# A change to a kernel

A Trainium2 kernel in raw Bass. Each change is traced through the code before it is run; then its result is given, and at the end why.

## The inputs

From the reference program:

~~~python
D_MODEL = 1024
BATCH = 1
SEQ = 512
DEPTH = 1
SSD_HEADDIM = 64
SSD_HEADS = 24
SSD_INNER = SSD_HEADS * SSD_HEADDIM
SSD_GROUPS = 4
SSD_STATE = 128
SSD_CONV = 5
SSD_CHUNK = 128
SSD_BC = 2 * SSD_GROUPS * SSD_STATE
XBC_DIM = SSD_INNER + SSD_BC
S5_GROUP = 16
S5_WIDTH = 768
S5_GROUPS = S5_WIDTH // S5_GROUP
S5_STATE = 64
N_BRANCHES = 2
IN_COLS = SSD_INNER + XBC_DIM + 2 * SSD_HEADS + S5_WIDTH + N_BRANCHES * D_MODEL
SPLITS = (SSD_INNER, SSD_INNER + XBC_DIM, SSD_INNER + XBC_DIM + 2 * SSD_HEADS,
          SSD_INNER + XBC_DIM + 2 * SSD_HEADS + S5_WIDTH)
N_EXPERTS = 16
EXPERT_FF = 2816
CAPACITY_FACTOR = 2
DEEPNORM_ALPHA = (2.0 * DEPTH) ** 0.25
DEEPNORM_BETA = (8.0 * DEPTH) ** -0.25
LN_EPS = 1e-5
RMS_EPS = 1e-5
F32 = jnp.float32
kernel_name = "hybrid_ssd_s5_ec_moe_deepnorm"
~~~

The reference program's inputs, by name, type and shape:

~~~text
x: float32 [1, 512, 1024]
w_in: float32 [1, 1024, 6960]
conv_w: float32 [1, 5, 2560]
conv_b: float32 [1, 2560]
ssd_a_log_f: float32 [1, 24]
ssd_a_log_b: float32 [1, 24]
ssd_dt_bias_f: float32 [1, 24]
ssd_dt_bias_b: float32 [1, 24]
ssd_d: float32 [1, 24]
ssd_norm_g: float32 [1, 1536]
w_out_ssd: float32 [1, 1536, 1024]
s5_a_re_f: float32 [1, 48, 64]
s5_a_im_f: float32 [1, 48, 64]
s5_log_step_f: float32 [1, 48]
s5_a_re_b: float32 [1, 48, 64]
s5_a_im_b: float32 [1, 48, 64]
s5_log_step_b: float32 [1, 48]
s5_b_re: float32 [1, 48, 64, 16]
s5_b_im: float32 [1, 48, 64, 16]
s5_c_re: float32 [1, 48, 16, 64]
s5_c_im: float32 [1, 48, 16, 64]
s5_d: float32 [1, 768]
w_glu_a: float32 [1, 768, 1024]
w_glu_b: float32 [1, 768, 1024]
w_o: float32 [1, 1024, 1024]
ln1_g: float32 [1, 1024]
ln1_b: float32 [1, 1024]
w_router: float32 [1, 1024, 16]
w_e1: float32 [1, 16, 1024, 2816]
w_e3: float32 [1, 16, 1024, 2816]
w_e2: float32 [1, 16, 2816, 1024]
ln2_g: float32 [1, 1024]
ln2_b: float32 [1, 1024]
~~~

## The kernel

This version passes the check below. Parts that the changes do not touch are left out, as marked.

~~~python
from contextlib import ExitStack
import numpy as np
import concourse.bass as bass
from concourse import mybir
F32 = mybir.dt.float32
ALU = mybir.AluOpType
ACT = mybir.ActivationFunctionType
AX = mybir.AxisListType
P = 128
D_MODEL, SEQ = 1024, 512
KT = D_MODEL // P
TT = SEQ // P
HEADS, HEADDIM, GROUPS = 24, 64, 4
HG = HEADS // GROUPS
# ... lines 15 to 21 left out
T = 4
NC = SEQ // T
PARAMS = 24
QB = 4
# ... lines 26 to 28 left out
COL_DT = COL_XBC + XBC
COL_U = COL_DT + 2 * HEADS
COL_GA = COL_U + S5_W
COL_GB = COL_GA + D_MODEL
# ... lines 33 to 43 stand in the diff
TWO_PI = 2 * np.pi
PI_1 = 6.28125
PI_2 = float(np.float32(np.floor((TWO_PI - PI_1) * 2 ** 22) / 2 ** 22))
PI_3 = float(np.float32(TWO_PI - PI_1 - PI_2))
ROUND = 12582912.0
PI_LIM = 3.1415925
class Space:
    def __init__(self, arena, at, end):
        self.arena, self.at, self.end = arena, at, end
    def take(self, *shape, parts=P):
        n = int(np.prod(shape))
        v = self.arena[0:parts, self.at:self.at + n]
        self.at += n
        assert self.at <= self.end, (self.at, self.end)
        if len(shape) > 1:
            names = "abcdef"[:len(shape)]
            v = v.rearrange(f"p ({' '.join(names)}) -> p {' '.join(names)}", **dict(zip(names, shape)))
        return v
class Steps:
    def __init__(self, eng, sem):
        self.eng, self.sem, self.n = eng, sem, 0
    def done(self, ins):
        ins.then_inc(self.sem, 1)
        self.n += 1
        return ins
    def wait(self):
        self.eng.wait_ge(self.sem, self.n)
    def link(self, ins):
        self.done(ins)
# ... lines 73 to 80 left out
def weight_slices():
    s = [("w_in", 0, KT, COL_U + P * U_SLICES[i], P * (U_SLICES[i + 1] - U_SLICES[i])) for i in range(3)]
    s += [("w_in", 0, KT, COL_DT, 2 * HEADS)]
    s += [("w_in", 0, KT, c0 + 512 * n, 512) for n in range(2) for c0 in (COL_GA, COL_GB)]
    s += [("w_in", 0, KT, COL_XBC + 512 * i, 512) for i in range(XBC // 512)]
    s += [("w_in", 0, KT, COL_Z + GI * g, GI) for g in range(GROUPS)]
    for n in range(2):
        s += [("glu_b", 0, 6, 512 * n, 512), ("glu_a", 0, 6, 512 * n, 512),
# ... lines 89 to 96 stand in the diff
        if u in aside:
            places.append(aside[u])
            behind.append(None)
            continue
        if at + n > end:
            at = start
        places.append(at)
        at += n
        behind.append(max([v for v in range(u) if places[v] < at and places[v] + sizes[v] > places[u]], default=None))
# ... lines 106 to 114 stand in the diff
    GATES = 4 * TT
    EARLY = 2
    FILLS = GATES + 4
    fills_before = [EARLY + 3 * q for q in range(NQ)] + [FILLS]
    fill_bank = lambda t: (4, 7)[(t - EARLY) % 3 % 2]
    FIRST_MIX = FIRST_Z + GROUPS
    NW = 2
# ... lines 122 to 126 left out
    cum_dram = nc.dram_tensor("cumulative_scratch", (2, TT * HEADS, P), F32, kind="Internal").ap()
    toep_dram = nc.dram_tensor("toeplitz_scratch", (S5_W, (2 * T - 1) * S5_K), F32, kind="Internal").ap()
    with ExitStack() as ctx:
        WORDS = 57040
        arena = ctx.enter_context(nc.sbuf_tensor("arena", [P, WORDS], F32))
        ps = ctx.enter_context(nc.psum_tensor("ps", [P, 8, 512], F32))
        def sem(name):
            return ctx.enter_context(nc.semaphore(name))
        C = Space(arena, 0, 2440)
        ident, eps_col = C.take(P), C.take(1)
        late_at = C.at
        m_le, m_gt, m_ge, m_lt, ones = (C.take(P) for _ in range(5))
        cum = arena[:, C.at - 3 * P:C.at - 3 * P + 2 * TT * HEADS].rearrange("p (d c h) -> p d c h", d=2, c=TT)
# ... lines 140 to 146 left out
        C0 = C.at
        W0 = WORDS - NW * KT * 512
        wring = Space(arena, W0, WORDS).take(NW, KT, 512)
        R = Space(arena, C0, W0)
        xT = R.take(KT, SEQ)
        router_words = 2 * KT * EXPERTS + 2 * EXPERTS
        top = W0 - router_words - S5_W // P * SEQ - INNER // P * SEQ
        H = Space(arena, top, W0)
        yT = H.take(INNER // P, SEQ)
        s5_end = H.at
        ysT = H.take(S5_W // P, SEQ)
        w_r, logit_rows = H.take(2, KT, EXPERTS), H.take(2, EXPERTS)
        uT = ysT
        S = Space(arena, R.at, s5_end)
        x_nat = S.take(TT, D_MODEL)
# ... lines 162 to 182 left out
        E = Space(arena, S.at, s5_end)
# ... lines 184 to 195 left out
        S = Space(arena, R.at, top)
# ... lines 197 to 201 left out
        ty5 = Space(arena, S.at - TT * GI, top).take(S5_W // P, SEQ)
# ... lines 203 to 206 left out
        S2 = Space(arena, S.at, top)
# ... lines 208 to 210 left out
        S = Space(arena, S.at, top)
        dmat, emat, gmat = S.take(2, HG, P), S.take(HG, P), S.take(2, HG, P)
        S = Space(arena, S2.at - 4 * SEQ, top)
# ... lines 214 to 217 left out
        S = Space(arena, late_at, top)
        small_at = S.at
        mix = S.take(TT, D_MODEL)
        mixT = S.take(2, KT, P)
        mix_end = S.at
        aside_at = S.at
        x_res = S.take(TT, D_MODEL)
        lnrow = S.take(2, D_MODEL)
        h = S.take(TT, D_MODEL)
        stats, mv = S.take(2, 6), S.take(TT, 4)
        hT = S.take(KT, P)
        ring_at = S.at
# ... lines 230 to 235 left out
        S = Space(arena, ring_at + 11640, top)
# ... lines 237 to 244 left out
        S = Space(arena, ring_at - TT * D_MODEL - 2 * 6 - TT * 4 - KT * P, ring_at)
# ... lines 246 to 260 left out
            return buf[:, 2 * r:2 * r + 2, HALF * q:HALF * q + HALF]
        quarters = ((1, 1), (0, 0), (0, 1), (1, 0))
        quarter_product = (P7, P2, P3, P4)
        def x_bank(c, j):
# ... lines 265 to 271 stand in the diff
        S3 = Space(arena, S.at, small_at + D_MODEL)
        selgT = Space(arena, S.at, small_at + D_MODEL).take(TT, P)
        logit, ex_t = S3.take(TT, EXPERTS), S3.take(TT, EXPERTS)
        sm = S3.take(3, TT)
        top64 = S3.take(2, CAP, parts=EXPERTS)
        threshold = S3.take(1, parts=EXPERTS)
        work = S3.take(2 * P, parts=EXPERTS)
        ones_l, m_le_l = S3.take(P), S3.take(P)
        above = S3.take(EXPERTS)
# ... lines 281 to 295 stand in the diff
        v_ready w_ready rot_angle rot_sin rot_ready gate_ps gate_copied g_stored sg_loaded bd_ready in_ready
        toep_ps toep_copied toep_built toep_stored toep_loaded wT_ps wT_copied F_ps par_ready conv_tap sel_built
        tab_ready X_ready y5_ps y5_copied y5_stored yT5_loaded ysT_ready terms_ready quarter_sums one_copied dve_step act_step
        pool_step m_cleared maps_cleared xbc_ps xbc_raw conv_done silu_done nat_ps nat_copied z_ps z_silu
        xw_ready st_ps carried cb_ps diff_min segm_exp diff_ready cum_stored dmat_ready bc_ready g_ready yd_ps gate_ready rms_sqrt
        yn_ready yt_ps yt_copied mix_ps mix_sig mix_read glu_done mix_ready mixT_ps mixT_copied wo_ps wo_read
# ... lines 302 to 331 stand in the diff
            for c in range(TT):
                sp.dma_start(x_nat[:, c], A["x"][0][P * c:P * c + P]).then_inc(x_loaded[c], 16)
            def released(i):
# ... lines 335 to 350 left out
            def slices(i0, i1):
                for i in range(i0, i1):
                    name, k0, nk, c0, w = SL[i]
                    if i >= NW:
                        sp.wait_ge(*released(i - NW))
                    src = w_rows[name].rearrange("(k p) n -> p k n", p=P)[:, k0:k0 + nk, c0:c0 + w]
                    sp.dma_start(wring[:, i % NW, 0:nk, 0:w], src).then_inc(slice_loaded[i % NW], 16)
            def toeplitz_blocks(q):
# ... lines 359 to 362 left out
                for b in range(2):
                    for t in range(T):
                        r0 = b * T * S5_K + t * S5_K
                        src = toep_dram.rearrange("(g b j) w -> b j g w", b=2, j=S5_K)[
                            b, :, QB * q:QB * q + QB, (T - 1 - t) * S5_K:(2 * T - 1 - t) * S5_K]
                        sp.dma_start(M[r0:r0 + S5_K, QB * q:QB * q + QB, b * T * S5_K:(b + 1) * T * S5_K], src).then_inc(s.toep_loaded, 16)
            def y_to_dram(q):
                sp.wait_ge(s.y5_copied, q + 1)
                for b in range(2):
                    for t in range(T):
                        r0 = b * T * S5_K + t * S5_K
                        dst = y_dram.rearrange("(g b k) t c -> b t k g c", b=2, k=S5_K)[b, t, :, QB * q:QB * q + QB, :]
                        sp.dma_start(dst, y5[r0:r0 + S5_K].rearrange("p (g c) -> p g c", g=QB)).then_inc(s.y5_stored, 16)
# ... lines 376 to 378 left out
            for b in range(2):
                for t in range(T):
                    r0 = b * T * S5_K + t * S5_K
                    sp.dma_start(U[r0:r0 + S5_K], u_dram.rearrange("(g b j) s c -> b s j g c", b=2, j=S5_K)[b, t]).then_inc(s.u_loaded, 16)
# ... lines 383 to 397 left out
            for i in range(GROUPS * TT):
# ... lines 399 to 401 left out
                rows = cum_dram[:, HEADS * c + HG * g:HEADS * c + HG * g + HG, :].rearrange("d h q -> d (h q)")
                sp.dma_start(cum_rows[:, i % 2].rearrange("p d h q -> p d (h q)"), rows.partition_broadcast(P)).then_inc(cum_loaded[i % 2], 16)
# ... lines 404 to 417 left out
            sp.dma_start(x_res, A["x"][0].rearrange("(t p) d -> p t d", p=P)).then_inc(s.xres_loaded, 16)
            sp.wait_ge(s.mix_ready, TT + 3)
            for i, name in enumerate(("ln1_g", "ln1_b")):
# ... lines 421 to 461 stand in the diff
            sp.wait_ge(s.out_stored, 16 * TT)
        def state_maps(eng, n, tmp, q):
            if q >= 1:
# ... lines 465 to 467 left out
            for d in range(2):
# ... lines 469 to 472 left out
                for t, (x, y) in enumerate(((p_re, b_re), (p_im, b_im), (p_re, b_im), (p_im, b_re))):
# ... lines 474 to 476 left out
                ins = eng.tensor_tensor(o[1], tmp[2], tmp[3], ALU.add)
                if d == 0:
                    n.link(ins)
                else:
                    ins.then_inc(s.w_ready, 1)
                    eng.wait_ge(s.w_ready, q + 1)
                    n.wait()
        @block.gpsimd
        def _(pool):
# ... lines 486 to 488 left out
            for m, step, op in ((ident, 1, ALU.is_equal), (m_le, 1, ALU.is_ge), (m_gt, -1, ALU.is_gt), (m_ge, -1, ALU.is_ge), (m_lt, 1, ALU.is_gt)):
# ... lines 490 to 498 left out
            def rotated(out, x, y, ready=None):
# ... lines 500 to 510 left out
                ins = pool.tensor_tensor(out[1], out[1], t[1], ALU.add)
                if ready is None:
                    n.link(ins)
                else:
                    ins.then_inc(ready, 1)
                    n.wait()
            def powers(table, level0):
# ... lines 518 to 521 left out
                while m < size:
                    k = level0 + m.bit_length() - 1
                    turn = [last(rot[:, r, k].rearrange("p d g -> p (d g)"), m) for r in range(2)]
                    rotated([table[:, r, :, m:2 * m] for r in range(2)], [table[:, r, :, 0:m] for r in range(2)], turn)
# ... lines 526 to 536 left out
            pool.tensor_tensor(w_r[:, 0], w_r[:, 0], last(ln1_cols[:, 0], EXPERTS), ALU.mult).then_inc(s.wr_scaled, 1)
# ... lines 538 to 603 left out
        def _(act):
            n = Steps(act, s.act_step)
            def f(out, in_, func, **kw):
                return act.activation(out, in_, func, **kw)
# ... lines 608 to 618 left out
            r0 = 0
            for name, rows in (("ssd_norm_g", INNER // P), ("ln1_g", KT), ("ln1_b", KT)):
                act.dma_start(vec_b[r0:r0 + rows], A[name][0].rearrange("(t p) -> t p", p=P)).then_inc(s.params_loaded, 16)
# ... lines 622 to 637 left out
            for c in range(S5_W // P):
                act.wait_ge(s.u_ps, c + 1)
                f(uT[:, c, :].rearrange("p (s c) -> p c s", s=T), ps[:, c % 2, :].rearrange("p (c s) -> p c s", s=T),
                  ACT.Copy).then_inc(s.u_copied, 1)
# ... lines 642 to 682 left out
            def first_channels(t, bank):
                act.wait_ge(s.gate_ps, t + 1)
                f(xraw0[:, t - GATES, 2:2 + SEQ], ps[:, bank, :], ACT.Copy).then_inc(s.gate_copied, 1)
            def toeplitz_copied(q):
# ... lines 687 to 689 left out
                f(toep_raw, ps[0:2 * S5_K, 4, :], ACT.Copy).then_inc(s.toep_copied, 1)
# ... lines 691 to 707 left out
            f(y5[0:TT * H, 0:2 * P], ps[0:TT * H, 3, 0:2 * P], ACT.Copy).then_inc(s.seg_exp, 1)
# ... lines 709 to 717 left out
            for q in range(NQ):
                toeplitz_copied(q)
                for j in range(QB):
# ... lines 721 to 724 left out
                    f(wT[:, i % 2].rearrange("p a b -> p (a b)"), ps[:, 5 + i % 2, :], ACT.Copy).then_inc(s.wT_copied, 1)
# ... lines 726 to 748 left out
            for b in range(1, XBC // 512 + 1):
                for j in range(4):
                    i = 4 * b + j
                    if i < 20:
# ... lines 753 to 758 left out
                        f(xraw[:, j, 2:2 + SEQ], ps[:, 5 + j if i < 6 else i % 2, :], ACT.Copy).then_inc(s.xbc_raw, 1)
                if b == 1:
                    conv_gates(0)
                for j in range(4):
                    i = 4 * (b - 1) + j
                    if i < 16:
                        act.wait_ge(s.nat_ps, i + 1)
                        src = ps[:, 2 + i % 2, :].rearrange("p (c w) -> p c w", c=TT)
                        dst = xs[:, :, P * i:P * i + P] if i < 12 else bn[:, :, P * (i - 12):P * (i - 11)]
                        f(dst, src, ACT.Copy).then_inc(s.nat_copied, 1)
# ... lines 769 to 820 left out
            def first_product_copied(m):
# ... lines 822 to 824 left out
                f(one, product(m, P1), ACT.Copy).then_inc(s.one_copied, 1)
# ... lines 826 to 829 left out
            for i, x in enumerate(quarter_product):
# ... lines 831 to 834 left out
            def mix_transposed(c):
                for j in range(2):
# ... lines 837 to 839 left out
                    f(mixT[:, c % 2, 4 * j:4 * j + 4, :].rearrange("p a b -> p (a b)"), ps[:, 2 * j, :], ACT.Copy).then_inc(s.mixT_copied, 1)
# ... lines 841 to 843 left out
            def x_transposed(c):
                for j in range(2):
# ... lines 846 to 848 left out
                    f(hT[:, 4 * j:4 * j + 4, :].rearrange("p a b -> p (a b)"), ps[:, x_bank(c, j), :], ACT.Copy).then_inc(s.hT_copied, 1)
# ... lines 850 to 864 left out
            def token_columns(p):
                for j in range(2):
                    act.wait_ge(s.xin_ps, KT + 2 * p + j - 1)
                    f(xin[:, 4 * j:4 * j + 4, :].rearrange("p a b -> p (a b)"), ps[:, j, :], ACT.Copy).then_inc(s.xin_copied, 1)
            def first_token_columns():
# ... lines 870 to 903 stand in the diff
                if c < TT - 1:
                    act.wait_ge(s.ln2_rows, 2 * c + 2)
                    act.wait_ge(s.ln2_scale, c + 1)
                    f(acc[:, c, :], acc[:, c, :], ACT.Copy, scale=mv[:, c, 3:4]).then_inc(s.ln2_scaled, 1)
        @block.tensor
        def _(pe):
            def mm(out, lhsT, rhs, a, z):
                return pe.matmul(out, lhsT, rhs, start=a, stop=z)
# ... lines 912 to 918 left out
            for i in range(2 * TT):
                c, j = divmod(i, 2)
                pe.wait_ge(x_loaded[c], 16)
                if i >= 2:
                    pe.wait_ge(s.xT_copied, i - 1)
                for k in range(4):
                    r = pe.transpose(ps[:, i % 2, P * k:P * k + P], x_nat[:, c, P * (4 * j + k):P * (4 * j + k + 1)], ident)
                r.then_inc(s.xT_ps, 1)
            def parameters_transposed():
                pe.wait_ge(s.params_loaded, 16 * PARAMS)
                pe.wait_ge(s.ls_filled, 1)
                for r in range(2):
                    for q in range(GP // 8):
                        pe.transpose(ps[:, 2 + r, P * q:P * q + P], c_nat[:, q, r, :], ident)
                for i in range(6):
                    pe.transpose(ps[:, 4, GP * i:GP * i + GP], par_raw[:, i, :], ident[0:GP, 0:GP])
                pe.transpose(ps[:, 4, 144:264], vec_a, ident[0:120, 0:120])
                pe.transpose(ps[:, 4, 264:292], vec_b, ident[0:28, 0:28])
                pe.transpose(ps[0:2 * S5_K, 4, 292:316], vec_d, ident[0:GP, 0:GP]).then_inc(s.vec_ps, 1)
            pe.wait_ge(s.xT_copied, KT)
            for i in range(S5_W // P):
# ... lines 940 to 945 left out
                for k in range(KT):
                    r = mm(ps[:, i % 2, :], w[:, k, P * (i - i0):P * (i - i0) + P], xT[:, k, :], k == 0, k == KT - 1)
                r.then_inc(s.u_ps, 1)
            w = slice_wait()
            for c in range(TT):
                for k in range(KT):
                    r = mm(ps[:, 5, 48 * c:48 * c + 48], xT[:, k, P * c:P * c + P], w[:, k, 0:48], k == 0, k == KT - 1)
            r.then_inc(s.dt_ps, 1)
            gate_w = [None]
            def gate(t, bank):
# ... lines 956 to 958 left out
                for k in range(KT):
                    r = mm(ps[:, bank, :], xT[:, k, P * c:P * c + P], gate_w[0][:, k, :], k == 0, k == KT - 1)
                r.then_inc(s.gate_ps, 1)
            def first_channels(t, bank):
# ... lines 963 to 965 left out
                for k in range(KT):
                    r = mm(ps[:, bank, :], gate_w[0][:, k, P * j:P * j + P], xT[:, k, :], k == 0, k == KT - 1)
# ... lines 968 to 972 left out
            for k in range(KT):
                r = mm(ps[:, 7, 0:2 * EXPERTS].rearrange("p (r e) -> p r e", r=2), ones, w_r[:, :, k, :], k == 0, k == KT - 1)
# ... lines 975 to 979 left out
            mm(ps[:, 6, 0:8 * H].rearrange("p (c h) -> p c h", c=TT), ones, da, True, True).then_inc(s.seg_ps, 1)
            def toeplitz(q):
# ... lines 982 to 986 left out
                for d in range(2):
                    i0 = 0 if d == 0 else S5_K
                    for g in range(QB):
                        at = (d * QB + g) * 64
                        for r in range(2):
                            ins = mm(ps[0:32, 4, at:at + 64], bpad[:, g, d, r, :], vc[:, q % 2, g, d, r, i0:i0 + 64], r == 0, r == 1)
                ins.then_inc(s.toep_ps, 1)
# ... lines 994 to 1046 left out
            for b in range(1, XBC // 512 + 1):
# ... lines 1048 to 1059 left out
                for j in range(4):
                    i = 4 * (b - 1) + j
                    if i < 16:
# ... lines 1063 to 1065 left out
                        src = xc[:, j, :] if i < 12 else bT[:, i - 12, :]
# ... lines 1067 to 1076 left out
            def added_states(g, j):
                for d, c in ((0, j), (1, TT - 1 - j)):
# ... lines 1079 to 1082 left out
                    mm(ps[:, state_bank[d], 0:GI], bn[:, c, P * g:P * g + P], xw[:, d, :], True, True).then_inc(s.st_ps, 1)
            def scores(i):
# ... lines 1085 to 1092 left out
                mm(ps[:, 4, 0:P], bT[:, g, q], cT[:, g, q], True, True).then_inc(s.cb_ps, 1)
# ... lines 1094 to 1171 left out
            for i in range(GROUPS * TT):
# ... lines 1173 to 1184 left out
                else:
                    if c == TT - 2:
                        pe.wait_ge(s.ysT_ready, S5_W // P)
                        mix_w.append(slice_wait())
# ... lines 1189 to 1199 left out
            def mix_transposed(c):
# ... lines 1201 to 1205 left out
                for j in range(2):
                    for k in range(4):
                        kk = 4 * j + k
                        r = pe.transpose(ps[:, 2 * j, P * k:P * k + P], mix[:, c, P * kk:P * kk + P], ident)
                    r.then_inc(s.mixT_ps, 1)
            def out_product(c, between, late):
# ... lines 1212 to 1216 left out
                for j in range(2):
                    if c == 0:
                        w_o.append(slice_wait())
                    for k in range(KT):
                        r = mm(ps[:, o_bank[c % 2][j], :], mixT[:, c % 2, k, :], w_o[j][:, k, :], k == 0, k == KT - 1)
                        if c and j and k == 3:
                            late(c - 1)
# ... lines 1224 to 1226 left out
            def x_transposed(c, j):
# ... lines 1228 to 1232 left out
                for k in range(4):
                    kk = 4 * j + k
                    r = pe.transpose(ps[:, x_bank(c, j), P * k:P * k + P], x_res[:, c, P * kk:P * kk + P], ident)
                r.then_inc(s.hT_ps, 1)
            def router(c):
                for k in range(KT):
                    if k % 4 == 0:
                        pe.wait_ge(s.hT_copied, 2 * c + k // 4 + 1)
                    r = mm(ps[:, 5, EXPERTS * c:EXPERTS * c + EXPERTS], hT[:, k, :], w_r[:, 0, k, :], k == 0, k == KT - 1)
                r.then_inc(s.logit_ps, 1)
            def affinities_transposed(c):
# ... lines 1244 to 1246 left out
                pe.transpose(ps[0:EXPERTS, 2, P * c:P * c + P], aff[:, c, :], ident).then_inc(s.affT_ps, 1)
# ... lines 1248 to 1266 left out
            pe.transpose(ps[:, 5, 0:EXPERTS], threshold.to_broadcast([EXPERTS, P]), ident[0:EXPERTS, 0:EXPERTS]).then_inc(s.threshold_ps, 1)
            pe.wait_ge(s.late_consts, 2)
            pe.wait_ge(s.over_ready, 2)
            counts = ps[:, 3, 0:TT * 2 * EXPERTS].rearrange("p (c o e) -> p c o e", c=TT, o=2)
            mm(counts, m_le_l, over, True, False)
            for c in range(1, TT):
# ... lines 1273 to 1356 stand in the diff
            def sums_so_far(c):
                for j in range(2):
                    mm(ps[:, 2 * c + j, :], ident, acc[:, c, 512 * j:512 * j + 512], True, False)
            pe.wait_ge(s.sel_built, 1)
            pe.wait_ge(s.h_ready, TT)
# ... lines 1362 to 1387 stand in the diff
                for j in range(2):
                    mm(ps[:, 2 * c + j, :], selgT[:, c, :], ye[:, 512 * j:512 * j + 512], False, True).then_inc(s.sc_ps, 1)
        @block.vector
        def _(dve):
            n = Steps(dve, s.dve_step)
            tt, ts, stt = dve.tensor_tensor, dve.tensor_scalar, dve.scalar_tensor_tensor
            def reduce_phase(out, x, k, tmp, ready=None):
# ... lines 1395 to 1400 left out
                if ready is None:
# ... lines 1402 to 1412 left out
            def maps(q):
# ... lines 1414 to 1420 left out
                for d in range(2):
# ... lines 1422 to 1425 left out
                    for t, (x, y) in enumerate(((p_re, c_re), (p_im, c_im), (p_re, c_im), (p_im, c_re))):
# ... lines 1427 to 1429 left out
                    ins = stt(out[:, :, d, 1, :], tv[2].rearrange("p g i k -> p g (i k)"), -1.0,
                               tv[3].rearrange("p g i k -> p g (i k)"), ALU.mult, ALU.subtract)
                    if d == 0:
                        n.link(ins)
                    else:
                        ins.then_inc(s.v_ready, 1)
# ... lines 1436 to 1454 left out
            n.done(tt(eye2, ident[0:32, 0:16], ident[0:32, 16:32], ALU.add))
# ... lines 1456 to 1721 left out
            def taken(m, i):
                if m % 3 == 0:
                    return
                hf, o = m // 3, quarter(mix[:, :, 512 * (m // 3):512 * (m // 3) + 512], *quarters[i])
                y = product(m, quarter_product[i])
                if m % 3 == 1:
                    dve.wait_ge(s.mix_sig, TT if not hf else TT + i + 1)
                    tt(o, y, quarter(sg_u, *quarters[i]), ALU.mult).then_inc(s.mix_read, 1)
                    dve.wait_ge(s.mix_read, 2 * TT * hf + i + 1)
                    tt(o, o, quarter(sg[:, hf, 1], *quarters[i]), ALU.mult).then_inc(s.glu_done, 1)
                else:
                    if hf or i:
                        dve.wait_ge(s.mix_ready, TT * hf + i)
                    t = tmix.rearrange("p (t w) -> p t w", t=2)
                    tt(t, y, quarter(sg[:, hf, 0], *quarters[i]), ALU.mult).then_inc(s.mix_read, 1)
                    dve.wait_ge(s.mix_read, TT * (2 * hf + 1) + i + 1)
                    dve.wait_ge(s.glu_done, TT * hf + i + 1)
# ... lines 1739 to 1783 left out
            def logits(c):
                lg = logit[:, c, :]
                dve.wait_ge(s.logit_ps, c + 1)
                n.link(stt(lg, logit_rows[:, 0, :], mv[:, c, 0:1], ps[:, 5, EXPERTS * c:EXPERTS * c + EXPERTS], ALU.mult, ALU.subtract))
# ... lines 1788 to 1793 left out
            def greatest(i):
                dve.wait_ge(s.affT_ps, 2 * i + 2)
                src = ps[0:EXPERTS, 2, 256 * i:256 * i + 256]
                for r in range(CAP // 8):
                    best = top64[:, i, 8 * r:8 * r + 8]
                    n.link(dve.max(best, src))
                    if r + 1 < CAP // 8:
                        n.link(dve.match_replace(work, best, src, -1.0))
                        src = work
# ... lines 1803 to 1833 left out
            limit = first(ps[:, 5, 0:EXPERTS], TT)
# ... lines 1835 to 1842 left out
            counts = ps[:, 3, 0:TT * 2 * EXPERTS].rearrange("p (c o e) -> p c o e", c=TT, o=2)
# ... lines 1844 to 1846 left out
            def selection(p):
                numbers = slot_no.unsqueeze(1).unsqueeze(1).to_broadcast([P, TT, 2, CAP])
                if p >= 1:
                    dve.wait_ge(s.xin_ps, KT + 2 * p - 2)
                    dve.wait_ge(s.selT_ps, p)
# ... lines 1852 to 1863 stand in the diff
                    o = acc[:, c, 512 * j:512 * j + 512]
                    dve.wait_ge(s.sc_ps, 2 * TT * p + k + 1)
                    if p:
                        r = tt(o, o, ps[:, 6 + k % 2, :], ALU.add)
                    else:
# ... lines 1869 to 1883 stand in the diff
                    dve.wait_ge(s.sc_ps, 2 * TT * (PAIRS - 1) + 2 * c + j + 1)
                    n.done(dve.bn_stats(stats[:, j, :], ps[:, 2 * c + j, :]))
                n.wait()
                dve.bn_aggr(mv[:, c, 0:2], stats).then_inc(s.ln2_var, 1)
                dve.wait_ge(s.ln2_var, c + 1)
# ... lines 1889 to 1900 left out
def kernel(**inputs):
# ... lines 1902 to 1906 left out
    out = nc.dram_tensor("out", (1, SEQ, D_MODEL), F32, kind="ExternalOutput").ap()
    encoder(nc, aps, out)
    return run_bass_kernel_spmd(nc, [arrays], core_ids=[0]).results[0]["out"]
~~~

## The check

Each version is built for the chip and then run in the instruction-level simulator with its race detector on. The run must end, and the outputs must be finite and agree with the reference within bounds. A version can fail by a data race, a semaphore race, a deadlock, NaN or inf, wrong values, a read of memory that it has not written, or a refusal by the build. The simulator fills memory that was never written with NaN and refuses most reads of bytes that still belong to an earlier tile. The race detector takes semaphore waits and drains, with what follows from them, as order. Queue order serves between TensorE's matmuls and transposes, except in the row-tile case below; on another engine it does not order a compute instruction's write after an earlier compute instruction's read, whatever the distance. It also counts as data races, when nothing orders them, two engines on one PSUM bank and 32-partition quadrant, reads included; two matmuls from different row tiles of one tiling mode into one bank and quadrant; and two Pool instructions in which different Q7 cores both read or both write the same 16 partitions, the cores being counted from each operand's start partition. A wait on an engine's compute instruction covers its earlier compute instructions. Most reads of SBUF or PSUM bytes last written under another tensor's name are refused, padding included.

## Change 1, to the kernel above

~~~diff
--- before.py
+++ after.py
@@ -33,11 +33,11 @@
 EXPERTS, FF = 16, 2816
 CAP = 2 * SEQ // EXPERTS
 PAIRS = EXPERTS // 2
-BANKS = [(512 * i, min(512, FF - 512 * i)) for i in range(6)]
-ROW_BLOCKS = KT // 2
-BLOCKS = len(BANKS)
-LANDINGS = 12
-BY_ROWS = 2 * ROW_BLOCKS
+HALF_FF = FF // 2
+BANKS = [(512 * i, min(512, HALF_FF - 512 * i)) for i in range(3)]
+RUN = (4, 4, 11)
+ROW_WORDS = (FF, FF, D_MODEL)
+LANDINGS = 16
 U_SLICES = (0, 1, 4, 6)
 ALPHA = 2.0 ** 0.25
 EPS = 1e-5
@@ -89,8 +89,14 @@
               ("w_out", 0, 6, 512 * n, 512), ("w_out", 6, 6, 512 * n, 512)]
     s += [("w_o", 0, KT, 0, 512), ("w_o", 0, KT, 512, 512)]
     return s
-def expert_groups():
-    return [g for p in range(PAIRS) for g in [(w, p, j) for w in range(2) for j in range(ROW_BLOCKS)] + [(2, p, j) for j in range(BLOCKS)]]
+def expert_pieces():
+    cuts = lambda x, w, j: {
+        (0, 0): [0, 1, 2, 3, 4], (0, 1): [0, 4] if j == 0 else [0, 1, 2, 3, 4],
+        (0, 2): [0, 3, 8, 11] if j == 0 else [0, 6, 11],
+        (1, 0): [0, 4] if j == 0 else [0, 3, 4],
+        (EXPERTS - 1, 2): [0, 11] if j == 0 else [0, 6, 9, 11]}.get((x, w), [0, RUN[w]])
+    return [(x, w, j, r0, r1) for x in range(EXPERTS) for w in range(3) for j in range(2)
+            for r0, r1 in zip(cuts(x, w, j)[:-1], cuts(x, w, j)[1:])]
 def ring_places(sizes, start, end, aside):
     at, places, behind = start, [], []
     for u, n in enumerate(sizes):
@@ -106,9 +112,9 @@
     return places, behind
 def encoder(nc, A, out):
     SL = weight_slices()
-    GROUPS_E = expert_groups()
-    group_at = {g: i for i, g in enumerate(GROUPS_E)}
-    unit_size = [2 * FF if g[0] < 2 else BANKS[g[2]][1] // P * D_MODEL for g in GROUPS_E for e in range(2)]
+    PIECES = expert_pieces()
+    piece_size = [(r1 - r0) * ROW_WORDS[w] for x, w, j, r0, r1 in PIECES]
+    piece_of = {(x, w, j, r): i for i, (x, w, j, r0, r1) in enumerate(PIECES) for r in range(r0, r1)}
     FIRST_GATE = 4
     FIRST_XBC = FIRST_GATE + 4
     FIRST_Z = FIRST_XBC + XBC // 512
@@ -265,7 +271,6 @@
             return 0 if c == TT - 1 and j else 1
         o_bank = ((3, 4), (6, 7))
         acc = x_res
-        ASIDE = 7
         S = Space(arena, small_at, mix_end)
         slot_no = S.take(CAP)
         aff, slotv = S.take(TT, EXPERTS), S.take(TT, EXPERTS)
@@ -281,15 +286,12 @@
         S = Space(arena, S3.at, mix_end)
         over = S.take(TT, 2, EXPERTS)
         hid_at = S.at
-        hid = S.take(FF)
+        hid, hidT = S.take(HALF_FF), S.take(HALF_FF // P, P)
         sel, selg = S.take(TT, 2, CAP), S.take(TT, 2, CAP)
         xin = S.take(KT, P)
-        pieces = [(u, e) for u in range(len(unit_size)) for e in (range(2) if u < 2 * BY_ROWS else (0,))]
-        piece_size = [FF if u < 2 * BY_ROWS else unit_size[u] for u, e in pieces]
-        piece_at = {piece: i for i, piece in enumerate(pieces)}
-        aside = {piece_at[0, 0]: hid_at, piece_at[ASIDE, 0]: aside_at, piece_at[ASIDE, 1]: aside_at + FF}
+        aside = {piece_of[0, 0, 1, 3]: hid_at, piece_of[0, 1, 1, 3]: aside_at, piece_of[0, 2, 0, 0]: aside_at + FF}
         piece_place, piece_behind = ring_places(piece_size, ring_at, WORDS, aside)
-        unit_landings = [sum(1 for v, e in pieces if v <= u and v % LANDINGS == u % LANDINGS) for u in range(len(unit_size))]
+        piece_landings = [i // LANDINGS + 1 for i in range(len(PIECES))]
         ye = hT.rearrange("p a b -> p (a b)")
         names = """b_loaded params_loaded broadcasts_loaded consts_ready xT_ps xT_copied vec_ps u_ps u_copied u_stored u_loaded
         dt_ps dt_abs dt_exp dt_ln da_ready seg_ps seg_exp ls_filled step_exp exponent_ready tanh_sin_done
@@ -302,30 +304,24 @@
         var_ready std_ready h_ready xres_loaded ln_loaded hT_ps hT_copied wr_loaded logit_ps max_ready
         rexp_done aff_ready affT_ps late_consts threshold_ready threshold_ps over_ready slot_ps wr_scaled rows_ps
         sel_ready xin_ps xin_copied
-        selT_ps selT_copied up_ps silu_half hid_ready hidT_ps hidT_copied y_ps ye_copied sc_ps acc_added group_used ln2_var
+        selT_ps selT_copied up_ps silu_half hid_ready hidT_ps hidT_copied y_ps ye_copied sc_ps acc_added piece_used ln2_var
         ln2_std ln2_rows ln2_scale ln2_scaled ln2_ready ln2_last out_stored""".split()
         sems = {n: sem(n) for n in names}
         x_loaded = [sem(f"x_loaded_{i}") for i in range(TT)]
         slice_loaded = [sem(f"slice_loaded_{i}") for i in range(NW)]
         cum_loaded = [sem(f"cum_loaded_{i}") for i in range(2)]
-        unit_loaded = [sem(f"unit_loaded_{i}") for i in range(LANDINGS)]
+        piece_loaded = [sem(f"piece_loaded_{i}") for i in range(LANDINGS - TT)] + x_loaded
         s = type("Sems", (), sems)
         w_rows = {n: w_dram[n] for n in w_dram}
-        unit_released, n_used = [], 0
-        for i, (which, p, j) in enumerate(GROUPS_E):
-            if i < BY_ROWS:
-                whole = j == ROW_BLOCKS - 1
-                unit_released += [(s.group_used, n_used + 1), (s.up_ps, 6 * (which + 1)) if whole else (s.group_used, n_used + 2)]
-                n_used += 1 if whole else 2
-            elif which < 2 and j == ROW_BLOCKS - 1:
-                unit_released += 2 * [(s.up_ps, 6 * (2 * p + which + 1))]
-            elif which == 2 and j == BLOCKS - 1:
-                unit_released += 2 * [(s.y_ps, 2 * (p + 1))]
+        piece_released, n_used = [], 0
+        for x, w, j, r0, r1 in PIECES:
+            if j == 1 and r1 == RUN[w]:
+                piece_released.append((s.up_ps, 3 * (2 * x + w + 1)) if w < 2 else (s.y_ps, x + 1))
             else:
                 n_used += 1
-                unit_released += 2 * [(s.group_used, n_used)]
-        def landed(u):
-            return unit_loaded[u % LANDINGS], 16 * unit_landings[u]
+                piece_released.append((s.piece_used, n_used))
+        def landed(i):
+            return piece_loaded[i % LANDINGS], 16 * (piece_landings[i] + (i % LANDINGS >= LANDINGS - TT))
         block = ctx.enter_context(nc.Block())
         @block.sync
         def _(sp):
@@ -421,41 +417,39 @@
                 sp.dma_start(lnrow[:, i, :], A[name][0].partition_broadcast(P)).then_inc(s.ln_loaded, 16)
             w_e = [A["w_e1"][0], A["w_e3"][0], A["w_e2"][0]]
             sp.wait_ge(s.mix_ready, 2 * TT)
-            def piece_loaded(u, e):
-                which, p, j = GROUPS_E[u // 2]
-                at, n_ = piece_place[piece_at[u, e]], piece_size[piece_at[u, e]]
-                if u < 2 * BY_ROWS:
-                    src = w_e[which][2 * p + e][256 * j:256 * j + 256].rearrange("(p k) d -> k p d", k=2)[u % 2]
-                else:
-                    rows = (256 * j, 2) if which < 2 else (BANKS[j][0], BANKS[j][1] // P)
-                    src = w_e[which][2 * p + u % 2][rows[0]:rows[0] + P * rows[1]].rearrange("(p k) d -> p (k d)", k=rows[1])
-                sp.dma_start(arena[:, at:at + n_], src).then_inc(unit_loaded[u % LANDINGS], 16)
-            early = [(0, 1)] + [(u, e) for u in range(1, 6) for e in range(2)]
-            late = [(0, 0), (8, 0), (6, 1), (6, 0), (ASIDE, 0), (ASIDE, 1)]
-            assert all(piece_place[piece_at[piece]] + FF <= W0 - router_words for piece in early)
-            assert all(piece_behind[piece_at[piece]] is None for piece in early + late)
-            assert piece_place[piece_at[8, 0]] >= W0 + KT * 512 and piece_place[piece_at[6, 1]] >= W0
-            for u, e in early:
-                piece_loaded(u, e)
+            def load(i):
+                x, w, j, r0, r1 = PIECES[i]
+                n_ = RUN[w]
+                src = w_e[w][x][P * n_ * j:P * n_ * (j + 1)].rearrange("(p k) d -> p k d", k=n_)[:, r0:r1].rearrange("p k d -> p (k d)")
+                sp.dma_start(arena[:, piece_place[i]:piece_place[i] + piece_size[i]], src).then_inc(piece_loaded[i % LANDINGS], 16)
+            row = lambda w, k: piece_of[0, w, k // 4, k % 4]
+            early = [row(0, k) for k in range(7)] + [row(1, 0)]
+            late = [row(0, 7)] + [row(1, k) for k in (6, 5, 4, 7)] + [piece_of[0, 2, 0, 0]]
+            assert all(piece_place[i] + piece_size[i] <= W0 - router_words for i in early)
+            assert all(piece_behind[i] is None for i in early + late) and len(early + late) <= LANDINGS
+            assert piece_place[row(1, 6)] >= W0 + KT * 512
+            for i in early:
+                load(i)
             sp.wait_ge(s.mixT_ps, 2 * TT)
-            piece_loaded(0, 0)
+            load(row(0, 7))
             sp.wait_ge(s.wo_ps, 2 * TT - 1)
-            piece_loaded(8, 0)
+            load(row(1, 6))
             sp.wait_ge(s.wo_ps, 2 * TT)
-            piece_loaded(6, 1)
+            load(row(1, 5))
             sp.wait_ge(s.max_ready, TT)
-            piece_loaded(6, 0)
+            load(row(1, 4))
             sp.wait_ge(s.hT_ps, 2 * (TT - 1))
             sp.wait_ge(s.h_ready, TT - 1)
-            piece_loaded(ASIDE, 0)
+            load(row(1, 7))
             sp.wait_ge(s.h_ready, TT)
-            piece_loaded(ASIDE, 1)
-            for i, (u, e) in enumerate(pieces):
-                if (u, e) not in early + late:
-                    freed = [pieces[piece_behind[i]][0]] if piece_behind[i] is not None else []
-                    freed += [u - LANDINGS] if u >= LANDINGS else []
-                    sp.wait_ge(*unit_released[max(freed)])
-                    piece_loaded(u, e)
+            load(piece_of[0, 2, 0, 0])
+            for i in range(len(PIECES)):
+                if i not in early + late:
+                    freed = [piece_behind[i]] if piece_behind[i] is not None else []
+                    freed += [i - LANDINGS] if i >= LANDINGS else []
+                    if freed:
+                        sp.wait_ge(*piece_released[max(freed)])
+                    load(i)
             for c in range(TT):
                 sp.wait_ge(*((s.ln2_ready, c + 1) if c < TT - 1 else (s.ln2_last, 1)))
                 sp.dma_start(out[0][P * c:P * c + P], acc[:, c, :]).then_inc(s.out_stored, 16)
@@ -870,34 +864,35 @@
                 for k in range(KT):
                     act.wait_ge(s.xin_ps, k + 1)
                     f(xin[:, k, :], ps[:, 6 + k % 2, P * (k // 2):P * (k // 2) + P], ACT.Copy).then_inc(s.xin_copied, 1)
-            def gated(p):
+            def gated(x):
                 for i, (c0, w) in enumerate(BANKS):
-                    act.wait_ge(s.up_ps, 12 * p + i + 1)
+                    act.wait_ge(s.up_ps, 6 * x + i + 1)
                     f(hid[:, c0:c0 + w], ps[:, i, 0:w], ACT.Silu).then_inc(s.silu_half, 1)
-            def hidden_columns(p, banks):
-                for i in banks:
-                    c0, w = BANKS[i]
-                    act.wait_ge(s.hidT_ps, 6 * p + i + 1)
-                    f(hid[:, c0:c0 + w], ps[:, i, 0:w], ACT.Copy).then_inc(s.hidT_copied, 1)
-            def expert_rows(p):
-                for j in range(2 if p + 1 < PAIRS else 1):
-                    act.wait_ge(s.y_ps, 2 * p + j + 1)
-                    if p >= 1:
-                        act.wait_ge(s.sc_ps, 2 * TT * p)
-                    f(ye[:, 512 * j:512 * j + 512], ps[:, 6 + j, :], ACT.Copy).then_inc(s.ye_copied, 1)
+            def hidden_columns(x):
+                for i, (c0, w) in enumerate(BANKS):
+                    act.wait_ge(s.hidT_ps, 3 * x + i + 1)
+                    f(hidT[:, 4 * i:4 * i + w // P, :].rearrange("p a b -> p (a b)"), ps[:, 3 + i, 0:w], ACT.Copy).then_inc(s.hidT_copied, 1)
+            def expert_rows(x):
+                e = x % 2
+                act.wait_ge(s.y_ps, x + 1)
+                if e == 0 and x:
+                    act.wait_ge(s.sc_ps, 2 * TT * (x // 2))
+                for n_ in range(2 if x + 1 < EXPERTS else 1):
+                    f(ye[64 * e:64 * e + 64, 512 * n_:512 * n_ + 512], ps[64 * n_:64 * n_ + 64, 6, :], ACT.Copy).then_inc(s.ye_copied, 1)
             first_token_columns()
-            for p in range(PAIRS):
-                gated(p)
-                hidden_columns(p, range(6))
-                if p == 0:
-                    act.wait_ge(s.up_ps, 12)
+            for x in range(EXPERTS):
+                p = x // 2
+                gated(x)
+                hidden_columns(x)
+                if x % 2 == 0:
+                    act.wait_ge(s.selT_ps, p + 1)
+                    f(selgT.rearrange("p a b -> p (a b)"), ps[:, 2, :], ACT.Copy).then_inc(s.selT_copied, 1)
+                elif p + 1 < PAIRS:
+                    token_columns(p + 1)
+                expert_rows(x)
+                if x == 0:
                     for i, name in enumerate(("ln2_g", "ln2_b")):
                         act.dma_start(lnrow[:, i, :], A[name][0].partition_broadcast(P)).then_inc(s.ln_loaded, 16)
-                act.wait_ge(s.selT_ps, p + 1)
-                f(selgT.rearrange("p a b -> p (a b)"), ps[:, 2, :], ACT.Copy).then_inc(s.selT_copied, 1)
-                if p + 1 < PAIRS:
-                    token_columns(p + 1)
-                expert_rows(p)
             for c in range(TT):
                 act.wait_ge(s.ln2_var, c + 1)
                 f(mv[:, c, 2:3], mv[:, c, 1:2], ACT.Sqrt, bias=eps_col).then_inc(s.ln2_std, 1)
@@ -1273,84 +1268,75 @@
                 mm(counts[:, c:], ones_l, over[:, 0:TT - c], False, False)
             pe.wait_ge(s.over_ready, 3)
             mm(counts[:, :, 1, :], ones_l, first(above, TT), False, True).then_inc(s.slot_ps, 1)
-            def unit(u, e=0):
-                pe.wait_ge(*landed(u))
-                at = piece_place[piece_at[u, e]]
-                return arena[:, at:at + piece_size[piece_at[u, e]]]
-            def weights(g):
-                return [unit(2 * group_at[g] + e) for e in range(2)]
+            def weight_row(x, w, j, r):
+                i = piece_of[x, w, j, r]
+                if r == PIECES[i][3]:
+                    pe.wait_ge(*landed(i))
+                at = piece_place[i] + (r - PIECES[i][3]) * ROW_WORDS[w]
+                return arena[:, at:at + ROW_WORDS[w]]
+            def row_used(ins, x, w, j, r):
+                at_end = j == 1 and r + 1 == RUN[w]
+                if r + 1 == PIECES[piece_of[x, w, j, r]][4] and not at_end:
+                    ins.then_inc(s.piece_used, 1)
             def gathered(o, kk):
-                cols = [h[:, c, 256 * (kk // 2):256 * (kk // 2) + 256].rearrange("q (p t) -> q t p", t=2)[:, kk % 2, :] for c in range(TT)]
+                cols = [h[:, c, 512 * (kk // 4):512 * (kk // 4) + 512].rearrange("q (p t) -> q t p", t=4)[:, kk % 4, :] for c in range(TT)]
                 for c in range(TT):
                     r = mm(o, cols[c], sel[:, c].rearrange("p a b -> p (a b)"), c == 0, c == TT - 1)
                 return r
             def first_gather(k):
                 gathered(ps[:, 6 + k % 2, P * (k // 2):P * (k // 2) + P], k).then_inc(s.xin_ps, 1)
-            def gather(p):
+            def gather(p, j):
                 pe.wait_ge(s.sel_built, p + 1)
-                for j in range(2):
-                    pe.wait_ge(s.hidT_copied, 6 * (p - 1) + j + 1)
-                    for k in range(4):
-                        r = gathered(ps[:, j, P * k:P * k + P], 4 * j + k)
-                    r.then_inc(s.xin_ps, 1)
-            def up(p, which):
-                for j in range(ROW_BLOCKS):
-                    by_rows = group_at[which, p, j] < BY_ROWS
-                    if not by_rows:
-                        w = weights((which, p, j))
-                    for k in (2 * j, 2 * j + 1):
-                        if by_rows:
-                            w = [unit(2 * group_at[which, p, j] + k % 2, e) for e in range(2)]
-                            pe.wait_ge(s.xin_copied, k + 1)
-                        for i, (c0, n_) in enumerate(BANKS):
-                            if k == 0 and which:
-                                pe.wait_ge(s.silu_half, 6 * p + i + 1)
-                            for e in range(2):
-                                at = c0 if by_rows else FF * (k % 2) + c0
-                                r = mm(ps[64 * e:64 * e + 64, i, 0:n_], xin[:, k, 64 * e:64 * e + 64], w[e][:, at:at + n_], k == 0, k == KT - 1)
-                            if k == KT - 1:
-                                r.then_inc(s.up_ps, 1)
-                        if by_rows:
-                            if k < KT - 1:
-                                r.then_inc(s.group_used, 1)
-                            if which == 0 and k + 2 < KT:
-                                first_gather(k + 2)
-                    if j < ROW_BLOCKS - 1 and not by_rows:
-                        r.then_inc(s.group_used, 1)
-                    if j == 1 and which == 0 and p:
-                        scatter(p - 1)
-            def turn(p):
-                for i, (c0, w) in enumerate(BANKS):
-                    pe.wait_ge(s.hid_ready, 6 * p + i + 1)
-                    block = hid[:, c0:c0 + w].rearrange("q (p k) -> q k p", k=w // P)
-                    for t in range(w // P):
-                        r = pe.transpose(ps[:, i, P * t:P * t + P], block[:, t, :], ident)
-                    r.then_inc(s.hidT_ps, 1)
-            def down(p, blocks):
-                for j in blocks:
-                    pe.wait_ge(s.hidT_copied, 6 * p + j + 1)
-                    w = weights((2, p, j))
-                    c0, last_t = BANKS[j][0], BANKS[j][1] // P - 1
-                    for t in range(last_t + 1):
-                        for n_ in range(2):
-                            for e in range(2):
-                                r = mm(ps[64 * e:64 * e + 64, 6 + n_, :], hid[:, c0 + P * t + 64 * e:c0 + P * t + 64 * e + 64],
-                                       w[e][:, 1024 * t + 512 * n_:1024 * t + 512 * n_ + 512], j == 0 and t == 0, j == BLOCKS - 1 and t == last_t)
-                            if j == BLOCKS - 1 and t == last_t:
-                                r.then_inc(s.y_ps, 1)
-                    if j < BLOCKS - 1:
-                        r.then_inc(s.group_used, 1)
+                pe.wait_ge(s.silu_half, 3 * 2 * p)
+                for k in range(4):
+                    r = gathered(ps[:, j, P * k:P * k + P], 4 * j + k)
+                r.then_inc(s.xin_ps, 1)
+            def up(x, which):
+                e = x % 2
+                for k in range(KT):
+                    w = weight_row(x, which, k // 4, k % 4)
+                    if x == 0 and which == 0:
+                        pe.wait_ge(s.xin_copied, k + 1)
+                    for i, (c0, n_) in enumerate(BANKS):
+                        for hf in range(2):
+                            at = HALF_FF * hf + c0
+                            r = mm(ps[64 * hf:64 * hf + 64, 3 * which + i, 0:n_], xin[:, k, 64 * e:64 * e + 64], w[:, at:at + n_], k == 0, k == KT - 1)
+                        if k == KT - 1:
+                            r.then_inc(s.up_ps, 1)
+                    row_used(r, x, which, k // 4, k % 4)
+                    if x == 0 and which == 0 and k + 2 < KT:
+                        first_gather(k + 2)
+                    if k == 3 and which == 0 and x and not e:
+                        scatter(x // 2 - 1)
+            def turn(x):
+                pe.wait_ge(s.hid_ready, 3 * (x + 1))
+                blocks = hid.rearrange("q (p t) -> q t p", t=RUN[2])
+                for t in range(RUN[2]):
+                    r = pe.transpose(ps[:, 3 + t // 4, P * (t % 4):P * (t % 4) + P], blocks[:, t, :], ident)
+                    if t % 4 == 3 or t == RUN[2] - 1:
+                        r.then_inc(s.hidT_ps, 1)
+            def down(x, j):
+                for t in range(RUN[2]):
+                    if j == 0 and t % 4 == 0:
+                        pe.wait_ge(s.hidT_copied, 3 * x + t // 4 + 1)
+                    w = weight_row(x, 2, j, t)
+                    for n_ in range(2):
+                        r = mm(ps[64 * n_:64 * n_ + 64, 6, :], hidT[:, t, 64 * j:64 * j + 64], w[:, 512 * n_:512 * n_ + 512],
+                               j == 0 and t == 0, j == 1 and t == RUN[2] - 1)
+                    row_used(r, x, 2, j, t)
+                if j == 1:
+                    r.then_inc(s.y_ps, 1)
             def scatter(p):
                 for k in range(2 * TT):
                     c, j = divmod(k, 2)
                     if k < 2:
-                        pe.wait_ge(s.ye_copied, 2 * p + 2)
+                        pe.wait_ge(s.ye_copied, 4 * p + 4)
                     else:
                         pe.wait_ge(s.acc_added, 2 * TT * p + k - 1)
                     mm(ps[:, 6 + k % 2, :], selgT[:, c, :], ye[:, 512 * j:512 * j + 512], True, True).then_inc(s.sc_ps, 1)
             def gates_transposed(p):
                 pe.wait_ge(s.sel_ready, p + 1)
-                pe.wait_ge(s.hidT_copied, 6 * p + 3)
+                pe.wait_ge(s.silu_half, 3 * (2 * p + 1))
                 for k in range(TT):
                     r = pe.transpose(ps[:, 2, P * k:P * k + P], selg[:, k].rearrange("p a b -> p (a b)"), ident)
                 r.then_inc(s.selT_ps, 1)
@@ -1362,26 +1348,36 @@
             pe.wait_ge(s.wo_read, 2 * TT)
             first_gather(0)
             first_gather(1)
-            for p in range(PAIRS):
-                if p:
+            for x in range(EXPERTS):
+                p = x // 2
+                if x and x % 2 == 0:
                     pe.wait_ge(s.xin_copied, KT + 2 * p)
-                    pe.wait_ge(s.selT_copied, p)
-                up(p, 0)
-                up(p, 1)
-                turn(p)
-                if p:
+                if x % 2:
+                    pe.wait_ge(s.selT_copied, p + 1)
+                up(x, 0)
+                pe.wait_ge(s.hidT_copied, 3 * x)
+                up(x, 1)
+                if x % 2 == 0:
+                    gates_transposed(p)
+                elif p + 1 < PAIRS:
+                    gather(p + 1, 0)
+                elif x % 2:
+                    pe.wait_ge(s.silu_half, 3 * EXPERTS)
+                    sums_so_far(0)
+                turn(x)
+                if x % 2 and p + 1 < PAIRS:
+                    gather(p + 1, 1)
+                if x % 2 == 0 and x:
                     pe.wait_ge(s.acc_added, 2 * TT * p)
-                down(p, range(3))
-                gates_transposed(p)
-                if p + 1 < PAIRS:
-                    gather(p + 1)
-                else:
-                    pe.wait_ge(s.hidT_copied, 6 * PAIRS)
-                    pe.wait_ge(s.selT_copied, PAIRS)
-                    for c in range(TT - 1):
+                elif x:
+                    pe.wait_ge(s.ye_copied, 2 * x)
+                down(x, 0)
+                if x == EXPERTS - 1:
+                    pe.wait_ge(s.hidT_copied, 3 * EXPERTS)
+                    for c in range(1, TT - 1):
                         sums_so_far(c)
-                down(p, range(3, BLOCKS))
-            pe.wait_ge(s.ye_copied, 2 * PAIRS)
+                down(x, 1)
+            pe.wait_ge(s.ye_copied, 2 * EXPERTS)
             for c in range(TT):
                 if c == TT - 1:
                     sums_so_far(c)
@@ -1852,12 +1848,12 @@
                 tt(sel, numbers, last(slotv[:, :, 2 * p:2 * p + 2], CAP), ALU.is_equal).then_inc(s.sel_built, 1)
                 dve.wait_ge(s.sel_built, p + 1)
                 tt(selg, sel, last(aff[:, :, 2 * p:2 * p + 2], CAP), ALU.mult).then_inc(s.sel_ready, 1)
-            def hidden(p):
+            def hidden(x):
                 for i, (c0, w) in enumerate(BANKS):
-                    dve.wait_ge(s.silu_half, 6 * p + i + 1)
-                    dve.wait_ge(s.up_ps, 12 * p + 6 + i + 1)
+                    dve.wait_ge(s.silu_half, 3 * x + i + 1)
+                    dve.wait_ge(s.up_ps, 6 * x + 3 + i + 1)
                     o = hid[:, c0:c0 + w]
-                    tt(o, o, ps[:, i, 0:w], ALU.mult).then_inc(s.hid_ready, 1)
+                    tt(o, o, ps[:, 3 + i, 0:w], ALU.mult).then_inc(s.hid_ready, 1)
             def accumulate(p):
                 for k in range(2 * TT):
                     c, j = divmod(k, 2)
@@ -1869,15 +1865,16 @@
                         r = stt(o, h[:, c, 512 * j:512 * j + 512], ALPHA, ps[:, 6 + k % 2, :], ALU.mult, ALU.add)
                     r.then_inc(s.acc_added, 1)
             selection(0)
-            for p in range(PAIRS):
-                if p:
+            for x in range(EXPERTS):
+                p = x // 2
+                if x and x % 2 == 0:
                     accumulate(p - 1)
-                hidden(p)
-                if p + 1 < PAIRS:
+                hidden(x)
+                if x % 2 == 0 and p + 1 < PAIRS:
                     selection(p + 1)
-            dve.wait_ge(s.y_ps, 2 * PAIRS)
+            dve.wait_ge(s.y_ps, EXPERTS)
             dve.wait_ge(s.sc_ps, 2 * TT * (PAIRS - 1))
-            dve.tensor_copy(ye[:, 512:1024], ps[:, 7, :]).then_inc(s.ye_copied, 1)
+            dve.tensor_copy(ye[64:128, 512:1024], ps[64:128, 6, :]).then_inc(s.ye_copied, 1)
             dve.wait_ge(s.ln_loaded, 64)
             for c in range(TT):
                 for j in range(2):
~~~

### Trace

1. The diff, hunk by hunk.
- Constants: `HALF_FF` = 1408, `BANKS` = (0,512),(512,512),(1024,384), `RUN`, `ROW_WORDS`, `LANDINGS` 12 to 16.
- `expert_pieces`, `piece_size`, `piece_of` replace groups and units.
- Layout: `hid` 1408 plus `hidT` 11×128; new `aside`.
- Semaphores: `piece_loaded` is 12 new ones plus the four `x_loaded`; `piece_used`, `piece_released`.
- SP: `load`, early and late lists, the main loop.
- ACT: `gated`, `hidden_columns`, `expert_rows` per expert; the lnrow load moves.
- PE: up into banks 0-2 and 3-5, turn into 3-5, down into bank 6, gather in 0 and 1, gates in 2.
- DVE: `hidden` on banks 3-5, the loop per expert, the last `ye` copy.

2. Do the index maps agree? `load` puts row 512j+4p+k of w1/w3 on partition p; `gathered` takes `(p t)` with t=4 inside 512-column halves, the same row. `up` puts column 1408·hf+c on partitions 64·hf. `turn` takes t=11, so `hidT[p,t,64j+slot]` is ff 1408j+11p+t; the w2 load gives 1408j+11p+k. They match. `down` puts output half n_ on partitions 64n_ and `expert_rows` undoes that into `ye[64e.., 512n_..]`.

3. Piece numbers. Expert 0: w1 is 0-7, w3 is 8 (four rows) and 9-12, w2 is 13,14,15 and 16,17. Expert 1 is 18-24, then six each; expert 15 is 103-110, 111 in all. Early is 0-6 and 8, late is 7,11,10,9,12,13: fourteen distinct landings.

4. Space. `late_at` is 129, `mix_end` 6273, `ring_at` 17565. `hid_at`: 129+192=321, S3 to 1118, `over` to 1246; hid and hidT to 4062, sel and selg to 5086, xin to 6110, below 6273 by 163 words. In the ring, 0-6 end at 37277 and 8 ends at 48541; the assert limit is 48848-288=48560. Pieces 9, 10, 11 start at 48541, 51357, 54173 and end at 56989, under 57040. The old layout had eleven 2816-word pieces ending at 48541 and the same three slots, each loaded behind the same waits. The asserts hold (54173 ≥ 52944).

5. Ring reuse. Piece 14 (5120 words) wraps to 17565-22685, behind 1; 15 is behind 2; 16 behind 5; 17 behind 6; 18 behind 8; 19 (48285-56733) behind 11; 20 wraps, behind 14. Each waits on an earlier index that PE consumes without needing the new one. PE consumes in `PIECES` order, so `max(freed)` covers the lower ones. `row_used` skips exactly the `j == 1 and r1 == RUN[w]` ends, which use `up_ps` or `y_ps`; the counts follow the same order.

6. Can a landing wait be met by the wrong DMA? Load i waits for release of i-16, which PE frees only after waiting for it. Pieces 12-15 fall on `x_loaded`, already at 16; `landed` gives 32. PE's waits for 16 precede everything SP waits on before those loads. Closed.

7. Does piece 7 under `hid` get overwritten early? At k=7 bank i reads columns c0.. and 1408+c0.., then raises `up_ps`; `gated` writes only hid c0..c0+w, read by that bank's hf=0 matmul. `hidT` covers the upper half and is written after `hidT_ps`. Closed.

8. Pieces 12 and 13 lie at 6273-12161, over x_res and lnrow. The load waits keep `h_ready` TT-1 and TT, covering the same extents. The accumulator is first written in accumulate(0), after scatter(0) at expert 2. The new lnrow load follows `expert_rows(0)`, hence `y_ps` 1, after piece 13 was read.

9. Banks 0-2. Expert 0 fills them; Silu reads; `gates_transposed(0)` waits `silu_half` 3 and writes bank 2. Expert 1 waits `selT_copied` 1. `gather(1,0)` waits `silu_half` 6, all of expert 1; expert 2 waits `xin_copied` KT+2. At 15, `silu_half` 48 precedes sums in banks 0 and 1.

10. Banks 3-5. `up(x,1)` waits `hidT_copied` 3x, so ACT is out; DVE's reads were covered by `hid_ready` 3x before turn(x-1). `turn` waits `hid_ready` 3(x+1). Transposes raise `hidT_ps` at t=3, 7, 10, one per bank, so ACT copies bank 3 while PE is in bank 4. At 15 the sums in 2-5 wait `hidT_copied` 48.

11. Bank 6. Even x waits `acc_added` 8p, odd x waits `ye_copied` 2x. Scatter waits `ye_copied` 4p+4, which is every copy of its pair. Two open groups share bank 6 on partitions 0-63 and 64-127. The Trainium skill's PSUM page says first_mm clears bits only in the quadrants written and that groups in different quadrants are independent; the halves of each up bank rest on the same rule.

12. SBUF reuse. `hidT` for x is rewritten after ACT's wait on `y_ps` x; `hid` after `hidT_ps` 3x. `xin` is rewritten after `hidden_columns` of the odd expert, past its last up. `selgT` is rewritten after `hidT_ps` of the even expert, past scatter. `sel` and `selg` wait for `xin_ps` and `selT_ps`.

13. Is there a cycle? `gather(p+1,0)` needs selection(p+1), which follows hidden(2p) and needs `selT_ps` p+1, issued before turn(2p). `token_columns` needs `gather(p+1,1)`, issued before down, and precedes `expert_rows`. Scatter in up(2p+2) needs DVE accumulate, placed before hidden(2p+2). No wait looks forward.

14. The tail. ACT copies one half at x=15 and DVE the other: total 30+1+1=32, as PE waits. Both read bank 6, on different quadrants. DVE's `sc_ps` 56 covers scatter(6)'s reads. Sums use acc after `acc_added` 56, waited at x=14.

15. Is `ps[64:128]` into `ye[0:64]` legal on ACT? Each operand has its own start address, and both starts are quadrant-aligned; the Trainium skill does not say otherwise for ScalarE.

16. No fault was found. The riskiest access is the per-bank Silu over the live piece 7, closed by the `up_ps` increment after both halves of that bank. The forecast is a pass; the remaining doubt lies in omitted lines and the shifted-partition copy.

Verdict before the run: it passes the check (chance of passing: 83 in 100).

### Result

The version passed the check.

## Why change 1 passed

A near version failed with a data race:

~~~text
PsumBankConflict: PSUM bank conflict (core 0): PE WRITE(ps) and the earlier Activation READ(ps) both use PSUM bank 0, partitions 0-31, and nothing orders them: the earlier instruction is Activation instruction #656 and engine PE is only synchronized with Activation instructions through #653.
Prior Instruction I-2168 : ACT Activation wait:S[up_ps]>=91 out=[dt.float32@arena_set+1246:[[57040, 128], [1, 512]]] in=[dt.float32@ps_set:[[4096, 128], [1, 512]], 0, 1, 0] func=ActivationFunctionType.Silu  update:S[silu_half]++1
[cut]
~~~

From that version to this one:

~~~diff
--- before.py
+++ after.py
@@ -1362,5 +1362,6 @@
                 elif p + 1 < PAIRS:
                     gather(p + 1, 0)
-                else:
+                elif x % 2:
+                    pe.wait_ge(s.silu_half, 3 * EXPERTS)
                     sums_so_far(0)
                 turn(x)
@@ -1373,4 +1374,5 @@
                 down(x, 0)
                 if x == EXPERTS - 1:
+                    pe.wait_ge(s.hidT_copied, 3 * EXPERTS)
                     for c in range(1, TT - 1):
                         sums_so_far(c)
~~~

The tightest place is expert 15, where PE starts `sums_so_far(0)` before `turn(15)`. Those matmuls write banks 0 and 1, which held w1's products and which ACT's `gated(15)` reads as `ps[:, i, 0:w]`. `pe.wait_ge(s.silu_half, 3 * EXPERTS)` keeps this right: 48 means all three Silus of all 16 experts have completed.

The near version went straight into the sums. Its message fits: the Silu waits for `up_ps` 91 = 6·15+1, so it is expert 15's bank 0, and it writes `hid` at arena word 1246. PE had waited for `selT_copied` 8 and `hidT_copied` 45. The ACT order is the `selgT` copy, two `ye` copies, then this Silu. If the Silu is #656, the `selgT` copy is #653, exactly how far the message says PE was synchronized. The condition `elif x % 2` selects the same expert as `else` did, so the wait is the difference at this place.

The deciding rule, that two engines may not use one PSUM bank and quadrant unordered, reads included, comes from the message. The Trainium skill's PSUM page agrees and calls it a hardware error. Before change 1 the sums stood behind a wait for every `hidT_copied`, which ACT reaches only after its Silus.

The trace in hindsight. The forecast was right. Step 9 decided it: "silu_half 48 precedes sums in banks 0 and 1" is the wait the near version lacked, though step 16 named the Silu over piece 7 as the riskiest access instead.

One false detail: step 8 says the load waits are "covering the same extents". The old second aside piece ended at 9089+2816 = 11905; the new one ends at 9089+3072 = 12161, 256 words further into `lnrow`. That the `h_ready` wait covers those reads rests on left-out lines; the simulator found no race there. Step 15 rested on a guess about shifted start partitions; the build and simulator accepted the copy, which says nothing about a chip run (not run). The other recounted numbers hold, among them 111 pieces, 163 spare words and `ye_copied` 32.

To carry over. When a change moves matmuls earlier into a PSUM bank that another engine reads, check that PE waits on that reader's last completion count for the bank, especially in the last iteration's branch, where other work replaces the usual one.
